# Rework of how the second half's normalised input is prepared (`next_h`): loads, staging depth, buffers used, and its place in the schedule

A Trainium2 kernel in Tile, reviewed for correctness before it was run.

## The reference

~~~python
import jax, jax.numpy as jnp
from jax import lax
import numpy as np
D_MODEL = 1024
BATCH = 1
SEQ = 1024
DEPTH = 1
GLA_HEADS = 4
GLA_DK = 128
GLA_DV = 256
GLA_RANK = 16
GLA_TAU = 16.0
GLA_CHUNK = 64
GLA_QK = GLA_HEADS * GLA_DK
GLA_V = GLA_HEADS * GLA_DV
SGU_GROUPS = 8
SGU_CH = D_MODEL // SGU_GROUPS
SGU_W = SGU_GROUPS * SGU_CH
SGU_CHUNK = 128
PEER_HEADS = 8
PEER_NKEYS = 128
PEER_NEXP = PEER_NKEYS * PEER_NKEYS
PEER_DQ = 256
PEER_TOPK = 16
PEER_BLOCK = 128
EPS = 1e-6
IN_SIZES = (GLA_QK, GLA_QK, GLA_V, GLA_V, GLA_RANK, SGU_W, SGU_W, D_MODEL, D_MODEL)
IN_WIDTH = sum(IN_SIZES)
IN_SPLITS = [int(s) for s in np.cumsum(IN_SIZES)[:-1]]
kernel_name = 'hybrid_gla_gmlp_peer_adaln'
def rms_norm(x, w):
    xf = x.astype(jnp.float32)
    y = xf * lax.rsqrt(jnp.mean(xf * xf, axis=-1, keepdims=True) + EPS)
    return (y * w.astype(jnp.float32)).astype(x.dtype)
def layer_norm(x, w, b):
    xf = x.astype(jnp.float32)
    mu = jnp.mean(xf, axis=-1, keepdims=True)
    xc = xf - mu
    y = xc * lax.rsqrt(jnp.mean(xc * xc, axis=-1, keepdims=True) + EPS)
    return (y * w.astype(jnp.float32) + b.astype(jnp.float32)).astype(x.dtype)
def modulate(h, shift, scale):
    return h * (1 + scale[:, None, :]) + shift[:, None, :]
def gla_chunked(q, k, v, log_a):
    B, T, H, dk = q.shape
    dv = v.shape[-1]
    C = GLA_CHUNK
    N = T // C
    f32 = jnp.float32
    def to_chunks(t):
        return t.astype(f32).reshape(B, N, C, H, t.shape[-1]).transpose(1, 0, 3, 2, 4)
    qc, kc, vc, lac = to_chunks(q) * dk ** -0.5, to_chunks(k), to_chunks(v), to_chunks(log_a)
    G = jnp.cumsum(lac, axis=-2)
    G_last = G[..., -1:, :]
    q_dec = qc * jnp.exp(G)
    k_inv = kc * jnp.exp(-G)
    k_tail = kc * jnp.exp(G_last - G)
    mask = jnp.tril(jnp.ones((C, C), dtype=bool))
    A = jnp.where(mask, jnp.einsum('nbhik,nbhjk->nbhij', q_dec, k_inv), 0.0)
    o_intra = jnp.einsum('nbhij,nbhjv->nbhiv', A, vc)
    def step(S, inp):
        qd, kt, vv, gl = inp
        o = jnp.einsum('bhik,bhkv->bhiv', qd, S)
        S = S * jnp.exp(gl)[..., 0, :, None] + jnp.einsum('bhjk,bhjv->bhkv', kt, vv)
        return S, o
    S0 = jnp.zeros((B, H, dk, dv), f32)
    _, o_inter = lax.scan(step, S0, (q_dec, k_tail, vc, G_last))
    o = o_intra + o_inter
    return o.transpose(1, 0, 3, 2, 4).reshape(B, T, H, dv).astype(q.dtype)
def spatial_gating(u, v, w_s, b_s, ln_w, ln_b):
    B, T, _ = v.shape
    N = T // SGU_CHUNK
    v = layer_norm(v, ln_w, ln_b)
    vg = v.reshape(B, N, SGU_CHUNK, SGU_GROUPS, SGU_CH)
    mask = jnp.tril(jnp.ones((SGU_CHUNK, SGU_CHUNK), dtype=bool))
    w = jnp.where(mask[None], w_s, 0)
    s = jnp.einsum('gij,bnjgc->bnigc', w, vg) + b_s.T[None, None, :, :, None]
    return u * s.reshape(B, T, SGU_W)
def peer(h, w_q, keys1, keys2, expert_down, expert_up):
    B, T, D = h.shape
    H, K = PEER_HEADS, PEER_TOPK
    q = jnp.einsum('btd,dq->btq', h, w_q).reshape(B, T, H, 2, PEER_DQ // 2)
    s1 = jnp.einsum('bthc,kc->bthk', q[..., 0, :], keys1).astype(jnp.float32)
    s2 = jnp.einsum('bthc,kc->bthk', q[..., 1, :], keys2).astype(jnp.float32)
    v1, i1 = lax.top_k(s1, K)
    v2, i2 = lax.top_k(s2, K)
    cand = (v1[..., :, None] + v2[..., None, :]).reshape(B, T, H, K * K)
    cidx = (i1[..., :, None] * PEER_NKEYS + i2[..., None, :]).reshape(B, T, H, K * K)
    top_s, pos = lax.top_k(cand, K)
    idx = jnp.take_along_axis(cidx, pos, axis=-1)
    g = jax.nn.softmax(top_s, axis=-1).astype(h.dtype)
    nb = (B * T) // PEER_BLOCK
    xb = h.reshape(nb, PEER_BLOCK, D)
    ib = idx.reshape(nb, PEER_BLOCK, H * K)
    gb = g.reshape(nb, PEER_BLOCK, H * K)
    def block(args):
        xx, ii, gg = args
        u = expert_down[ii]
        a = jax.nn.gelu(jnp.einsum('pd,ped->pe', xx, u), approximate=False)
        vv = expert_up[ii]
        return jnp.einsum('pe,ped->pd', gg * a, vv)
    return lax.map(block, (xb, ib, gb)).reshape(B, T, D)
def setup_inputs(seed: int = 0) -> dict:
    key = jax.random.key(seed)
    ks = jax.random.split(key, 24)
    f32 = jnp.float32
    L, D = DEPTH, D_MODEL
    def nrm(k, shape, scale):
        return jax.random.normal(k, shape, f32) * scale
    return {
        'x': nrm(ks[0], (BATCH, SEQ, D), 1.0),
        'c': nrm(ks[1], (BATCH, D), 1.0),
        'w_ada': nrm(ks[2], (L, D, 6 * D), 0.5 * D ** -0.5),
        'b_ada': nrm(ks[3], (L, 6 * D), 0.02),
        'norm1_w': 1.0 + nrm(ks[4], (L, D), 0.02),
        'w_in': nrm(ks[5], (L, D, IN_WIDTH), D ** -0.5),
        'w_alpha_up': nrm(ks[6], (L, GLA_RANK, GLA_QK), GLA_RANK ** -0.5),
        'b_alpha': nrm(ks[7], (L, GLA_QK), 0.1),
        'gla_norm_w': 1.0 + nrm(ks[8], (L, GLA_V), 0.02),
        'sgu_ln_w': 1.0 + nrm(ks[9], (L, SGU_W), 0.02),
        'sgu_ln_b': nrm(ks[10], (L, SGU_W), 0.02),
        'sgu_w': nrm(ks[11], (L, SGU_GROUPS, SGU_CHUNK, SGU_CHUNK), 0.5 * SGU_CHUNK ** -0.5),
        'sgu_b': 1.0 + nrm(ks[12], (L, SGU_GROUPS, SGU_CHUNK), 0.02),
        'w_out': nrm(ks[13], (L, D, D), D ** -0.5),
        'norm2_w': 1.0 + nrm(ks[14], (L, D), 0.02),
        'peer_w_q': nrm(ks[15], (L, D, PEER_HEADS * PEER_DQ), D ** -0.5),
        'peer_keys1': nrm(ks[16], (L, PEER_NKEYS, PEER_DQ // 2), (PEER_DQ // 2) ** -0.5),
        'peer_keys2': nrm(ks[17], (L, PEER_NKEYS, PEER_DQ // 2), (PEER_DQ // 2) ** -0.5),
        'peer_down': nrm(ks[18], (L, PEER_NEXP, D), D ** -0.5),
        'peer_up': nrm(ks[19], (L, PEER_NEXP, D), D ** -0.5),
        'final_norm_w': 1.0 + nrm(ks[20], (D,), 0.02),
    }
def reference(x, c, w_ada, b_ada, norm1_w, w_in, w_alpha_up, b_alpha, gla_norm_w,
              sgu_ln_w, sgu_ln_b, sgu_w, sgu_b, w_out, norm2_w, peer_w_q, peer_keys1,
              peer_keys2, peer_down, peer_up, final_norm_w):
    B, T, D = x.shape
    silu_c = jax.nn.silu(c)
    for l in range(DEPTH):
        mod = jnp.einsum('bd,de->be', silu_c, w_ada[l]) + b_ada[l]
        shift1, scale1, gate1, shift2, scale2, gate2 = jnp.split(mod, 6, axis=-1)
        h = modulate(rms_norm(x, norm1_w[l]), shift1, scale1)
        proj = jnp.einsum('btd,de->bte', h, w_in[l])
        q, k, v, r, a_lr, su, sv, g_a, g_b = jnp.split(proj, IN_SPLITS, axis=-1)
        z = jnp.einsum('btr,rk->btk', a_lr, w_alpha_up[l]) + b_alpha[l]
        log_a = jax.nn.log_sigmoid(z.astype(jnp.float32)) / GLA_TAU
        o = gla_chunked(q.reshape(B, T, GLA_HEADS, GLA_DK), k.reshape(B, T, GLA_HEADS, GLA_DK),
                        v.reshape(B, T, GLA_HEADS, GLA_DV), log_a.reshape(B, T, GLA_HEADS, GLA_DK))
        o = rms_norm(o, gla_norm_w[l].reshape(GLA_HEADS, GLA_DV)).reshape(B, T, GLA_V)
        o_gla = o * jax.nn.silu(r)
        o_sgu = spatial_gating(jax.nn.gelu(su, approximate=False), jax.nn.gelu(sv, approximate=False),
                               sgu_w[l], sgu_b[l], sgu_ln_w[l], sgu_ln_b[l])
        merged = jax.nn.sigmoid(g_a) * o_gla + jax.nn.sigmoid(g_b) * o_sgu
        y = jnp.einsum('bte,ed->btd', merged, w_out[l])
        x = x + gate1[:, None, :] * y
        h2 = modulate(rms_norm(x, norm2_w[l]), shift2, scale2)
        y2 = peer(h2, peer_w_q[l], peer_keys1[l], peer_keys2[l], peer_down[l], peer_up[l])
        x = x + gate2[:, None, :] * y2
    return rms_norm(x, final_norm_w)
_drawn_inputs = setup_inputs
def setup_inputs(seed=0):
    import zlib
    import numpy as np
    out = dict(_drawn_inputs(seed))
    spreads = {}
    factors = {'b_ada': 4.254,
     'norm1_w': 8.0,
     'b_alpha': 8.0,
     'gla_norm_w': 8.0,
     'sgu_ln_w': 8.0,
     'sgu_ln_b': 8.0,
     'sgu_b': 8.0,
     'norm2_w': 8.0,
     'peer_w_q': 8.0,
     'peer_keys1': 8.0,
     'peer_keys2': 8.0,
     'peer_down': 8.0,
     'peer_up': 8.0,
     'final_norm_w': 2.943}
    for name, (base, spread) in spreads.items():
        noise = np.random.default_rng([zlib.crc32(name.encode()), seed]).standard_normal(out[name].shape)
        drawn = base * np.exp(spread * noise) if base else spread * noise
        out[name] = __import__('jax').numpy.asarray(drawn.astype(out[name].dtype))
    for name, factor in factors.items():
        out[name] = (out[name] * factor).astype(out[name].dtype)
    return out
~~~

## The kernel before

This version passed the check below.

Parts that the change does not touch are left out, as marked.

~~~python
from contextlib import ExitStack, nullcontext
import concourse.bass as bass
import concourse.tile as tile
from concourse import mybir
from concourse._compat import with_exitstack
F32 = mybir.dt.float32
F32R = mybir.dt.float32r
I32 = mybir.dt.int32
U32 = mybir.dt.uint32
AF = mybir.ActivationFunctionType
OP = mybir.AluOpType
PSUM = bass.MemoryType.PSUM
DRAM = bass.MemoryType.DRAM
X = mybir.AxisListType.X
P = 128
D = 1024
KD = D // P
SEQ = 1024
HALF = 512
NHALF = SEQ // HALF
BH = HALF // P
NBLK = SEQ // P
DK = 128
DV = 256
RANK = 16
TAU = 16.0
EPS = 1e-6
NK = 128
TOPK = 16
PH = 8
NSEL = PH * TOPK
KS = 8
NCS = PH * (KS - 1)
NCAND = 20
GROUPS = ((0, 1, 2, 3), (4, 5, 6, 7))
NG = len(GROUPS)
GRP = {b: (g, i) for g, bs in enumerate(GROUPS) for i, b in enumerate(bs)}
ROW0 = (0, 16, 24, 32, 40, 44, 48, 52, 56)
NC_ = 64
NT = 9
NTR = (5, 5)
EB = 2
WS = 4
WT = 5
RD = 0.62
UVC = 4
RING = (1, 0, 1, 0, 2, 0)
RING9 = (2, 0, 1, 2, 0, 2, 1, 0, 2)
AH = 7
AHD = 5
HOLD = 12
PACK = 9
SHARE = 3
RP = .84
RP2 = .84
EARLY = ((5, 0, 4), (6, 0, 4), (7, 0, 6))
LOOK = 3
LATER = ((5, 4, 8), (6, 4, 8), (7, 6, 8))
HRB = (0, 1)
EB0 = 1
SQ = False
VB = 2
RA2 = 1.3
RP3 = 1.3
DIRECT = ((3,), (), (), ())
WARM = 10
YA = True
VV = (0, 1)
DIR = 4
RR = .5
RA = 1.0
NEG = -3.0e38
TINY = 1.1754944e-38
(G_V0, G_V1, G_QK0, G_QK1, G_R0, G_R1, G_A0, G_A1, G_SU0, G_SU1, G_SV0, G_SV1, G_B0, G_B1) = range(14)
@with_exitstack
def block_kernel(ctx: ExitStack, tc: tile.TileContext, x, xT, cT, w_ada, b_ada, b_adaT, n1T, w_inp, w_alr,
# ... lines 77 to 80 left out
    const = ctx.enter_context(tc.tile_pool(name="const", bufs=1))
    dram = ctx.enter_context(tc.tile_pool(name="dram", bufs=1, space=DRAM))
    def row_ap(src):
        return src.to_broadcast([P, D])
    ident = const.tile([P, P], F32, name="ident")
    iota = const.tile([P, EB * P], F32, name="iota")
    ones = const.tile([P, P], F32, name="ones")
    ltri = const.tile([P, P], F32, name="ltri")
    lane1 = const.tile([P, 1], F32, name="lane1")
    slot1 = const.tile([P, 2], F32, name="slot1")
    bit5 = const.tile([P, 5], U32, name="bit5")
    mhalf = const.tile([P, 16], F32, name="mhalf")
    rp = ctx.enter_context(tc.tile_pool(name="rp", bufs=1))
    jp = rp.tile([P, PH, KS - 1, 16], F32, name="jp", tag="v").rearrange("p h k j -> p (h k j)")[:, :P]
# ... lines 95 to 106 left out
    ctab = const.tile([P, 4, PH], F32, name="ctab")
    nc.gpsimd.iota(ctab, pattern=[[P * PH, 4], [1, PH]], base=0, channel_multiplier=0,
                   allow_small_or_imprecise_dtypes=True)
    def load_const(name, src, shape, pool=None):
        t = (pool or const).tile(shape, F32, name=name)
# ... lines 112 to 116 left out
    keyst = const.tile([P, 2, NK], F32, name="keyst")
    ebase = const.tile([P, NT], F32, name="ebase")
    nc.gpsimd.iota(ebase, pattern=[[P, NT]], base=0, channel_multiplier=0,
                   allow_small_or_imprecise_dtypes=True)
    mod = const.tile([P, 16], F32, name="mod")
    scol = const.tile([P, KD], F32, name="scol")
    sc = const.tile([P, KD], F32, name="sc")
# ... lines 124 to 126 left out
    rows_d = dram.tile([4, D], F32, name="rows_d")
    hn_d = dram.tile([P, 2, KD, HALF], F32, name="hn_d")
    x2_d = dram.tile([NBLK, P, D], F32, name="x2_d")
    h2_g = [dram.tile([len(bs), P, D], F32, name=f"h2_d{g}") for g, bs in enumerate(GROUPS)]
    h2_d = [h2_g[GRP[b][0]][GRP[b][1]] for b in range(NBLK)]
    s_g = [dram.tile([len(bs), P, PH * 2 * NK], F32, name=f"s_d{g}") for g, bs in enumerate(GROUPS)]
    yr_d = [dram.tile([P, D], F32, name=f"yr_d{g}") for g in range(NG)]
    y_d = [dram.tile([P, D], F32, name=f"y_d{b}") for b in range(BH)]
    ncs_of = [NCS] * NBLK + [TOPK] * NG
    tsh_d = [dram.tile([P, BH, 5 * NCS + 2], F32, name=f"tsh_d{i}") for i in range(NHALF)]
    ts_d = [tsh_d[b // BH][:, b % BH] for b in range(NBLK)]
    ts_d += [dram.tile([P, 5 * TOPK + 2], F32, name=f"ts_d{g}") for g in range(NG)]
    rt = ctx.enter_context(tc.tile_pool(name="rt", bufs=1))
    cnt = rt.tile([P, NBLK + 2 * NG], F32, name="cnt")
    start = rt.tile([P, NBLK + NG], F32, name="start")
    end = rt.tile([P, NBLK + NG], F32, name="end")
    flags = [rt.tile([P, len(bs), PH], F32, name=f"flags{g}") for g, bs in enumerate(GROUPS)]
    rtok = [rt.tile([P, 1], I32, name=f"rtok{g}") for g in range(NG)]
    rcol = [rt.tile([P, len(bs)], F32, name=f"rcol{g}") for g, bs in enumerate(GROUPS)]
    dixq = [[rt.tile([P, BH, 2], I32, name=f"dix{hf}_{q}") for q in range(4)] for hf in range(NHALF)]
    dgtq = [[rt.tile([P, BH, 2], F32, name=f"dgt{hf}_{q}") for q in range(4)] for hf in range(NHALF)]
    e4 = rt.tile([P, BH + 1], F32, name="e4")
    nc.vector.memset(e4, 0.0)
    def dcol(tabs, b, h):
        return tabs[b // BH][h // 2][:, b % BH, h % 2:h % 2 + 1]
    def rstd_of(dst, ss, n, eng=nc.vector, q=1.0):
        w = dst.shape[1]
        eng.tensor_scalar(dst, ss, q / n, q * EPS, op0=OP.mult, op1=OP.add)
        nc.gpsimd.tensor_tensor(dst, dst, mhalf[:, :w], op=OP.pow)
    def split_psum(hi, lo, ps):
        nc.scalar.activation(hi, ps, AF.Identity)
        nc.vector.tensor_tensor(lo, ps, hi.bitcast(F32), op=OP.subtract)
# ... lines 159 to 172 left out
    r2 = ctx.enter_context(tc.tile_pool(name="r2", bufs=1))
    aux = ctx.enter_context(tc.tile_pool(name="aux", bufs=2, space=PSUM))
# ... lines 175 to 187 left out
    def gates(pool, ts, H, n, tag):
        dd = pool.tile([P, H, n], F32, name="dd" + tag)
# ... lines 190 to 193 left out
        sm = pool.tile([P, H], F32, name="sm" + tag)
# ... lines 195 to 197 left out
    def select16(pool, tv, ti, H, tag):
        n = H * TOPK
        cand = pool.tile([P, H, NC_], F32, name="cand" + tag)
# ... lines 201 to 204 left out
        ts = pool.tile([P, H, TOPK], F32, name="ts" + tag)
        pos = pool.tile([P, H, TOPK], U32, name="pos" + tag)
        for h in range(H):
            tops16(ts[:, h], pos[:, h], cand[:, h])
        tif = pool.tile([P, H, 2, TOPK], F32, name="tif" + tag)
# ... lines 210 to 212 left out
        sel = pool.tile([P, 2, n], F32, name="sel" + tag)
        pi = pool.tile([P, 2, n], U32, name="pi" + tag)
        pf = pool.tile([P, 2, n], F32, name="pf" + tag)
        for c in (1, 0):
            bits = pool.tile([P, n, 4], U32, name="bits" + tag)
# ... lines 218 to 229 left out
            v = pool.tile([P, H, TOPK, 8], F32, name="v" + tag)
# ... lines 231 to 242 left out
    def pack_rare(tsel, n, col, rps, tag):
        g, rk = tsel[:, 2 * n:3 * n], tsel[:, 0:n]
        nz = r2.tile([P, n], F32, name="nz" + tag, tag="dd" + tag)
        inc = r2.tile([P, n], F32, name="inc" + tag, tag="ts" + tag)
# ... lines 247 to 250 left out
        pst = rps.tile([P, 1], F32, name="aux", tag="aux")
# ... lines 252 to 255 left out
        rki = r2.tile([P, n], I32, name="rki" + tag)
# ... lines 257 to 260 left out
        th = r2.tile([P, 3 * n + 2], F32R, name="th" + tag)
        tl = r2.tile([P, 2 * n], F32R, name="tl" + tag)
# ... lines 263 to 270 left out
    def pack_half(hf, tsel, rps):
# ... lines 272 to 274 left out
        wk = rp.tile([P, 2, BH, n], F32, name="wk", tag="so", bufs=2)
# ... lines 276 to 284 left out
        pst = rps.tile([P, BH], F32, name="aux", tag="aux")
# ... lines 286 to 290 left out
        off = r2.tile([P, BH], F32, name="off")
# ... lines 292 to 294 left out
        rki = rp.tile([P, BH, n], I32, name="rki", tag="bits")
# ... lines 296 to 299 left out
        th = rp.tile([P, BH, 3 * n + 2], F32R, name="th", tag="v")
        tl = rp.tile([P, BH, 2 * n], F32R, name="tl", tag="so", bufs=2)
# ... lines 302 to 310 left out
    def route(hf, q, tsel, tv, ti):
# ... lines 312 to 318 left out
        cand = r2.tile([P, R, NCAND], F32, name="cand")
        cidx = r2.tile([P, R, NCAND], F32, name="cidx")
        tif = r2.tile([P, R, 2, KS], F32, name="tif")
# ... lines 322 to 328 left out
        ts = r2.tile([P, R, KS], F32, name="ts")
        pos = r2.tile([P, R, KS], U32, name="pos")
# ... lines 331 to 335 left out
        v = rp.tile([P, R, K1, 16], F32, name="v")
        nc.scalar.activation(v, cidx[:, :, 0:16].unsqueeze(2).to_broadcast([P, R, K1, 16]), AF.Identity)
        dd, sm = yield from gates(r2, ts, R, KS, "")
        g7 = r2.tile([P, R], F32, name="g7")
# ... lines 340 to 350 left out
        bits = rp.tile([P, R, K1, 5], U32, name="bits")
# ... lines 352 to 361 left out
    def rare(gi, rps):
# ... lines 363 to 365 left out
        inc = r2.tile([P, n], F32, name="qinc")
        tq = r2.tile([P, n + 4], F32R, name="tq")
# ... lines 368 to 370 left out
        pst = rps.tile([P, 1], F32, name="aux", tag="aux")
        nc.tensor.matmul(pst, ltri, cnt[:, col:col + 1], start=True, stop=True)
        se = r2.tile([P, 2], F32, name="qse")
# ... lines 374 to 378 left out
        lt = r2.tile([P, P], F32, name="qlt", tag="cidx")
        E = r2.tile([P, P], F32R, name="qE", tag="th")
# ... lines 381 to 383 left out
        tps = rps.tile([P, n + 4], F32, name="tpq", tag="aux")
        nc.tensor.matmul(tps, E, tq, start=True, stop=True)
        tt = r2.tile([P, n + 4], F32, name="qt")
        nc.scalar.activation(tt, tps, AF.Identity)
        r = r2.tile([P, 4], F32, name="qr")
# ... lines 389 to 392 left out
        ix = r2.tile([P, 1], I32, name="qix")
# ... lines 394 to 398 left out
        sc = rp.tile([P, 2, NK], F32, name="qsc", tag="bits")
# ... lines 400 to 403 left out
        tv = r2.tile([P, 1, 2, TOPK], F32, name="qtv")
        ti = r2.tile([P, 1, 2, TOPK], U32, name="qti")
# ... lines 406 to 409 left out
        tsel = r2.tile([P, 3 * TOPK + 2], F32, name="qtsel")
# ... lines 411 to 417 left out
    rowp = ctx.enter_context(tc.tile_pool(name="rowp", bufs=3))
    def row(name, src, spread=True):
        t = rowp.tile([P, D], F32, name=name, tag="row")
        nc.scalar.dma_start(t, row_ap(src) if spread else src)
        return t
    b4 = ctx.enter_context(tc.tile_pool(name="b4", bufs=8))
# ... lines 424 to 426 left out
    def peer_pools(tag, side, uvb, hb, pwb, ahead, eb, own):
        pl = {"ahead": ahead, "own": own, "eb": eb, "ebufs": (ahead + 1) // eb + (3 if own else 2)}
        def pool(name, bufs, **kw):
            pl[name] = pp.enter_context(tc.tile_pool(name=name + tag, bufs=bufs, side=side, **kw))
# ... lines 431 to 435 left out
        if own:
            pl["hp"] = pp.enter_context(tc.tile_pool(name="hps", bufs=2, space=PSUM))
            pl["pa1"] = pp.enter_context(tc.tile_pool(name="pa1", bufs=1, space=PSUM))
        if not shared:
            shared["pa"] = pp.enter_context(tc.tile_pool(name="pa", bufs=1, space=PSUM, side="right"))
# ... lines 441 to 443 left out
    def load_h2(b):
        if b in resident:
            return resident[b]
        h2 = late["pool"].tile([P, D], F32, name="h2l", tag="v4") if late else rowp.tile([P, D], F32, name="h2l", tag="row")
# ... lines 448 to 453 left out
    def load_block(pl, b, h2):
        hh = hl = None
        if pl["own"] or b not in HRB:
# ... lines 457 to 460 left out
            hh = ph.tile([P, D], F32R, name="hh", tag="hh")
            hl = ph.tile([P, D], F32R, name="hl", tag="hl")
# ... lines 463 to 467 left out
        th = pl["pw"].tile([P, 3 * NCS + 2], F32R, name="thl")[:, :3 * n + 2]
        tl = pl["pw"].tile([P, 2 * NCS], F32R, name="tll")[:, :2 * n]
# ... lines 470 to 474 left out
    def pair(ul, name):
        if split_pair(ul):
            tags = ("b4", "b4") if ul is b4 else ("hh", "hl")
            return [ul.tile([P, D], F32, name=name + c, tag=t) for c, t in zip("uv", tags)]
        uv = ul.tile([P, 2 * D], F32, name=name, tag="uv")
# ... lines 480 to 486 left out
    def direct_list(pl, ul, b, h, h2):
        r = pl["pq"].tile([P, 3], F32, name="rd", bufs=max(pl["ahead"], AHD) + 4)
        return pl, b, h, h2, r, gather(ul, dcol(dixq, b, h))
    def direct_dot(ent):
# ... lines 491 to 495 left out
        W = pl["pq"].tile([P, P], F32, name="Wd", tag="W", bufs=3 if pl["own"] else 2)
        nc.scalar.activation(W, ident, AF.Identity, scale=r[:, 2:3])
        yield W, uv[1]
    def entry_list(pl, ul, Ej, blk):
# ... lines 500 to 502 left out
        tps = aux.tile([P, 3 * n + 2], F32, name="tps", tag="aux")
# ... lines 504 to 506 left out
        ts_ = pq.tile([P, 3 * NCS + 2], F32, name="ts_", bufs=2 if own else 1)[:, :3 * n + 2]
        nc.scalar.activation(ts_, tps, AF.Identity)
        r = pq.tile([P, 6], F32, name="r", bufs=pl["ahead"] + 4)
        jk = pq.tile([P, NCS], F32, name="jk", bufs=2)[:, :n]
        nc.vector.scalar_tensor_tensor(jk, ts_[:, 0:n], slot1[:, 0:1], ts_[:, n:2 * n],
                                       op0=OP.is_equal, op1=OP.mult, accum_out=r[:, 0:1])
        ix = pq.tile([P, 2], I32, name="ix", bufs=pl["ahead"] + 4)
# ... lines 514 to 516 left out
        if blk[1] is None:
            flip[0] = not flip[0]
            hr = pl["ph"].tile([P, D], F32, name="hr", tag="hh" if flip[0] else "hl")
# ... lines 520 to 524 left out
        e2 = pq.tile([P, P], F32 if own else F32R, name="e2", bufs=pl["ahead"] + 2)
        nc.vector.tensor_scalar(e2, iota[:, int(lane0(b)):int(lane0(b)) + P], ts_[:, 3 * n:3 * n + 1], None, op0=OP.is_equal)
        return pl, Ej, blk, r, uv, hr, e2
    def entry_dot(ent):
        pl, Ej, (_, hh, hl, _, _), r, uv, hr, e2 = ent
        if hr is None:
            for n in range(2):
                sl = slice(n * 512, (n + 1) * 512)
                hps = pl["hp"].tile([P, 512], F32, name="hps") if pl["own"] else aux.tile([P, 512], F32, name="hps", tag="aux")
# ... lines 534 to 549 left out
        W = pl["pq"].tile([P, P], F32, name="W", tag="W", bufs=3 if pl["own"] else 2)
# ... lines 551 to 562 left out
    def split_rows(ent):
        pl, _, _, r, uv, _, e2 = ent
        rows = []
        for n in range(2):
            v = uv[1][:, n * 512:(n + 1) * 512]
            vh = pl["pc"].tile([P, 512], F32R, name="vh", bufs=VB)
            vl = pl["pc"].tile([P, 512], F32R, name="vl", bufs=VB)
# ... lines 570 to 572 left out
        return e2, rows
    def split_add(e2, rows, acc, first, last):
        for n, (vh, vl) in enumerate(rows):
            sl = slice(n * 512, (n + 1) * 512)
            nc.tensor.matmul(acc[:, sl], e2, vh, start=first, stop=False)
            nc.tensor.matmul(acc[:, sl], e2, vl, start=False, stop=last)
    def rare_rows(pl, ul, b):
# ... lines 580 to 583 left out
        W = pl["pq"].tile([P, P], F32, name="Wr", tag="e2", bufs=pl["ahead"] + 2)
# ... lines 585 to 593 left out
    def rare_keep(pl, gi, acc):
        if pl["own"]:
            kept["rare"] = pl["ph"].tile([P, D], F32, name="yrk")
            nc.scalar.activation(kept["rare"], acc, AF.Identity)
            return
        y = pl["pt"].tile([P, 2 * D], F32, name="yk", tag="uv")
# ... lines 600 to 602 left out
    def rows_keep(pl, b, acc):
# ... lines 604 to 606 left out
        kept[b] = rowp.tile([P, D], F32, name="yb", tag="row") if b > BH else pl["ph"].tile([P, D], F32, name="yb")
        nc.scalar.activation(kept[b], acc, AF.Identity)
    late = {}
    def open_late(pool):
        late["pool"] = pool
        for name, src in (("g2row", rows_d[3:4, :]), ("fw", fin_w)):
            late[name] = pool.tile([P, D], F32, name=name, tag="v4")
# ... lines 614 to 618 left out
    def finish(pl, b, acc, part=False):
# ... lines 620 to 624 left out
        if b == NBLK - 1 and ready:
            fs = pl["pq"].tile([P, 4], F32, name="fs4")
# ... lines 627 to 647 left out
        fs = pl["pq"].tile([P, 2], F32, name="fs")
# ... lines 649 to 655 left out
    def peer_prep(pl, b, h2):
        blk = load_block(pl, b, h2)
        mid = pl["pw"].tile([P, NT], F32, name="mid")
        hw = pl["pw"].tile([P, 2], F32, name="hw")
# ... lines 660 to 664 left out
    def peer_E(pl, pb, j):
# ... lines 666 to 668 left out
        ea = pl["pq"].tile([P, eb * P], F32, name="ea", bufs=1)
        E = pl["pq"].tile([P, eb * P], F32R, name="E", bufs=pl["ebufs"])
# ... lines 671 to 677 left out
    def direct_rows(t4, bs):
# ... lines 679 to 693 left out
        for k, (b, h) in enumerate(todo):
            lists(k + 1)
            await_routing((b // BH, h // 2), weighted)
            if h == 0:
                y = rowp.tile([P, D], F32, name="yd", tag="row")
            u, v = ents.pop(k)
            r = r2.tile([P, 2], F32, name="rdr", bufs=4)
# ... lines 701 to 714 left out
    def peer_stream():
# ... lines 716 to 817 left out
        for k, (b, j) in enumerate(todo):
# ... lines 819 to 832 left out
            if (b, j) in opens:
# ... lines 834 to 837 left out
                accs[b] = use[-1]["pa1" if turn else "pa"].tile([P, D], F32, name="acc")
# ... lines 839 to 866 left out
    def peer_rest(pl, pg_):
        pc, pq = pl["pc"], pl["pq"]
        nw = NBLK + 2 * NG
        cps = aux.tile([1, nw], F32, name="cps", tag="aux")
        nc.tensor.matmul(cps, ones[:, 0:1], cnt, start=True, stop=True)
        more = pc.tile([1, nw + 1], F32, name="more")
        morei = pc.tile([1, 1], I32, name="morei")
# ... lines 874 to 881 left out
        with tc.If(rest > 0):
            for b in range(NBLK):
                gi, bi = GRP[b]
                h2 = load_h2(b)
                st = pl["pt"].tile([P, 2 * D], F32, name="gs", tag="uv").rearrange("p (a k) -> p a k", k=NK)
                nc.scalar.dma_start(st.rearrange("p a k -> p (a k)"), s_g[gi][bi])
                tv = pg_.tile([P, PH, 2, TOPK], F32, name="gtv")
                ti = pg_.tile([P, PH, 2, TOPK], U32, name="gti")
# ... lines 890 to 895 left out
                id_ = pg_.tile([P, NSEL], F32, name="gid")
                nc.vector.scalar_tensor_tensor(id_, sel[:, 0], float(NK), sel[:, 1], op0=OP.mult, op1=OP.add)
                y = pl["ph"].tile([P, D], F32, name="gy", tag="hh")
                nc.vector.memset(y, 0.0)
                kc = pg_.tile([P, 1], F32, name="gkc")
                nc.vector.memset(kc, 0.0)
                with tc.For_i(0, NSEL, 1):
                    jk = pg_.tile([P, NSEL], F32, name="gjk")
                    r = pg_.tile([P, 4], F32, name="gr")
                    nc.vector.scalar_tensor_tensor(jk, iota[:, :P], kc, id_, op0=OP.is_equal, op1=OP.mult,
                                                   accum_out=r[:, 0:1])
                    ix = pg_.tile([P, 1], I32, name="gix")
# ... lines 908 to 920 left out
    class Arena:
        def __init__(self, tiles):
            self.tiles, self.off, self.have = tiles, [0] * len(tiles), {}
        def tile(self, shape, dtype, name):
            if name not in self.have:
                n = 1
# ... lines 927 to 965 left out
    with ExitStack() as pa:
        wst_p = pa.enter_context(tc.tile_pool(name="wstage", bufs=WT))
        wsp = pa.enter_context(tc.tile_pool(name="wsplit", bufs=WS))
        big = pa.enter_context(tc.tile_pool(name="big", bufs=1))
        b2 = pa.enter_context(tc.tile_pool(name="b2", bufs=5))
        sm_p = pa.enter_context(tc.tile_pool(name="small", bufs=2))
        hTh = big.tile([P, KD, HALF], F32R, name="hTh")
        hTl = big.tile([P, KD, HALF], F32R, name="hTl")
        mm = pa.enter_context(tc.tile_pool(name="mm", bufs=4, space=PSUM))
        pg = ExitStack()
        v4 = pv.enter_context(tc.tile_pool(name="v4", bufs=4, side="right"))
        s1 = pv.enter_context(tc.tile_pool(name="s1", bufs=1, side="right"))
        gl = pg.enter_context(tc.tile_pool(name="gl", bufs=2, side="right"))
        g1 = pg.enter_context(tc.tile_pool(name="g1", bufs=1, side="right"))
        gps = pg.enter_context(tc.tile_pool(name="gps", bufs=2, space=PSUM, side="right"))
        def gauxt(shape):
            return gps.tile(shape, F32, name="gaux", tag="gaux")
        amask = g1.tile([P, P], I32, name="amask")
        nc.vector.tensor_scalar(amask, jp, 0.0, None, op0=OP.is_ge)
        balt = g1.tile([P, 4], F32, name="balt")
        sgub = s1.tile([P, 8], F32, name="sgub")
        wal = b2.tile([RANK, 512], F32, name="wal", tag="b2")
        walr = b2.tile([P, KD, RANK], F32, name="walr", tag="b2")
        wst = s1.tile([P, 8, P], F32, name="wst")
        walr_h = g1.tile([P, KD, RANK], F32R, name="walr_h")
        walr_l = g1.tile([P, KD, RANK], F32R, name="walr_l")
        wal_h = g1.tile([RANK, 512], F32R, name="wal_h")
        wal_l = g1.tile([RANK, 512], F32R, name="wal_l")
        tail = {}
        def put(eng, fn, *args, **kw):
            with tc.issue_after(tail[eng]) if eng in tail else nullcontext():
                tail[eng] = getattr(getattr(nc, eng), fn)(*args, **kw).ins
        def split_const(src, hi, lo):
            put("vector", "tensor_copy", hi, src)
            put("vector", "tensor_tensor", lo, src, hi.bitcast(F32), op=OP.subtract)
        def t4(name):
            return b4.tile([P, D], F32, name=name, tag="b4")
        def t2(name, dt=F32):
            return b2.tile([P, 512], dt, name=name, tag="b2")
        def auxt(shape):
            return aux.tile(shape, F32, name="aux", tag="aux")
# ... lines 1007 to 1017 left out
        class AdaCols:
            def __init__(self, kp):
# ... lines 1020 to 1022 left out
                self.acc = gl.tile([P, 2, w2], F32, name="adc", bufs=3)
                self.ps = auxt([P, 2, 2])
                self.wa = []
                for q in range(0, KD, 2):
                    wa = t4("wada").rearrange("p (a c f) -> p a c f", a=2, c=2)
                    src = w_ada[q * P:(q + 2) * P, :].rearrange("(a p) n -> p a n", p=P)
                    for c in range(2):
                        put("sync", "dma_start", wa[:, :, c], src[:, :, c * D + kp * w2:c * D + (kp + 1) * w2])
                    self.wa += [wa[:, 0], wa[:, 1]]
            def add(self, n):
                for _ in range(n):
# ... lines 1034 to 1036 left out
                    else:
                        put("vector", "scalar_tensor_tensor", self.acc, self.wa[q], sc[:, q:q + 1], self.acc,
                            op0=OP.mult, op1=OP.add)
            def product(self, src, rhs, first, last):
                for c in range(2):
                    for j in range(2):
                        put("tensor", "matmul", self.ps[:, c, j:j + 1], src[:, c, j * P:(j + 1) * P], rhs,
                            start=first and c == 0 and j == 0, stop=last and c == 1 and j == 1)
            def products(self, qs):
                for q in qs:
                    self.product(self.wa[q], sc[:, q:q + 1], q == self.direct[0], False)
            def close(self):
                self.product(self.acc, ones[:, 0:1], not self.direct, True)
            def store(self):
                k = 2 * self.kp
                put("vector", "tensor_tensor", mod.rearrange("p (c k) -> p c k", c=2)[:, :, k:k + 2], self.ps,
                    badat.rearrange("p (c k) -> p c k", c=2)[:, :, k:k + 2], op=OP.add)
                put("vector", "scalar_tensor_tensor", scol[:, k:k + 2], mod[:, KD + k:KD + k + 2], 1.0, n1t[:, k:k + 2],
                    op0=OP.add, op1=OP.mult)
        def ada_row(c, r):
# ... lines 1057 to 1073 left out
        def rstd_row(ss, eng, rrow):
            rstd = sm_p.tile([P, BH], F32, name="rstd")
            rstd_of(rstd, ss, D, eng)
            dg = t2("dg")
            nc.vector.tensor_tensor(dg.rearrange("p (i q) -> p i q", q=P), ident.unsqueeze(1).to_broadcast([P, BH, P]),
                                    rstd.unsqueeze(2).to_broadcast([P, BH, P]), op=OP.mult)
            rps = auxt([P, HALF])
            nc.tensor.matmul(rps, ones, dg, start=True, stop=True)
            nc.scalar.activation(rrow, rps, AF.Identity)
            return rrow
        def next_h(t0):
            ss = sm_p.tile([P, 2, BH], F32, name="ss")
            for i in range(BH):
                for n in range(2):
                    xb = gl.tile([P, HALF], F32, name="xb", tag="qs")
                    with tc.issue_after(last_wt[0]):
                        nc.sync.dma_start(xb, x[t0 + i * P:t0 + (i + 1) * P, n * HALF:(n + 1) * HALF])
                    nc.scalar.activation(xb, xb, AF.Square, accum_out=ss[:, n, i:i + 1])
                yield
            nc.vector.tensor_tensor(ss[:, 0], ss[:, 0], ss[:, 1], op=OP.add)
            rrow = rstd_row(ss[:, 0], nc.vector, gl.tile([P, HALF], F32, name="rrow", tag="ktok", bufs=1))
            yield
            xts = []
            for k in range(KD + 1):
                if k < KD:
                    xts.append(gl.tile([P, HALF], F32, name="xt", tag="qs"))
                    with tc.issue_after(last_wt[0]):
                        nc.sync.dma_start(xts[k], xT[k * P:(k + 1) * P, t0:t0 + HALF])
                if k:
                    j, xt = k - 1, xts[k - 1]
                    nc.vector.scalar_tensor_tensor(xt, xt, scol[:, j:j + 1], rrow, op0=OP.mult, op1=OP.mult)
                    hi = gl.tile([P, HALF], F32R, name="hi", tag="kk")
                    lo = gl.tile([P, HALF], F32R, name="lo", tag="kt", bufs=1)
                    nc.scalar.activation(hi, xt, AF.Identity, bias=mod[:, j:j + 1])
                    nc.vector.scalar_tensor_tensor(lo, xt, mod[:, j:j + 1], hi.bitcast(F32), op0=OP.add, op1=OP.subtract)
                    for n, t in enumerate((hi, lo)):
                        nc.scalar.dma_start(hn_d[:, n, j], t.bitcast(F32))
                yield
        hlast = []
        def first_group(src, evac, aps):
            pss = [mm.tile([P, 512], F32, name="mm", tag="mm") for _ in range(4)]
            cuts = [slice(i * P, (i + 1) * P) for i in range(4)]
            xts, wts = [], {}
            del plan[:KD]
            def fetch(kp):
                st = AdaCols(kp)
                for k in (2 * kp, 2 * kp + 1):
                    wts[k] = wst_p.tile([P, 512], F32, name="wt")
                    put("sync", "dma_start", wts[k], src[:, k, :])
                return st
            for k in range(0, KD, 2):
                xt = v4.tile([P, 2, HALF], F32, name="xt", tag="v4")
                for kk in range(2):
                    put("sync", "dma_start", xt[:, kk], xT[(k + kk) * P:(k + kk + 1) * P, 0:HALF])
                    xts.append(xt[:, kk])
            st = fetch(0)
            put("sync", "dma_start", walr, w_alr)
            acc = t2("sqa")
            warm = gauxt([P, 256])
            def keep_warm(src, n=1):
                for _ in range(n):
                    put("tensor", "matmul", warm[:, :src.shape[1]], ones, src, start=True, stop=True)
            keep_warm(ones, WARM)
            for k in range(KD):
                sq = rowp.tile([P, HALF], F32, name="sq", tag="row") if k else acc
                put("scalar", "activation", sq, xts[k], AF.Square)
                if 0 < k < KD - 1:
                    keep_warm(sq[:, 0:256])
# ... lines 1142 to 1150 left out
            rstd = sm_p.tile([P, BH], F32, name="rstd")
# ... lines 1152 to 1157 left out
            keep_warm(iota, 3)
            rps = auxt([P, HALF])
            put("tensor", "matmul", rps, ones, dg, start=True, stop=True)
            rrow = t2("rrow")
            put("scalar", "activation", rrow, rps, AF.Identity)
            st.add(len(st.chain))
            keep_warm(iota, 3)
# ... lines 1165 to 1174 left out
            def low(k):
                wh = wsp.tile([P, 512], F32R, name="wh")
                wl = wsp.tile([P, 512], F32R, name="wl")
# ... lines 1178 to 1191 left out
            for ka in range(0, KD, 2):
                kb = ka + 1
                if kb == KD - 1:
                    wh7 = wsp.tile([P, 512], F32R, name="wh")
                    wl7 = wsp.tile([P, 512], F32R, name="wl")
# ... lines 1197 to 1232 left out
        S = []
        for h in range(4):
            s0 = g1.tile([P, DV], F32, name=f"S{h}_0")
            s1 = g1.tile([P, DV], F32, name=f"S{h}_1")
# ... lines 1237 to 1239 left out
        for i in range(2):
            a = g1.tile([P, 4, P], F32, name=f"at{i}")
# ... lines 1242 to 1251 left out
        def weights_ahead(n):
            while plan and len(made) < n:
# ... lines 1254 to 1259 left out
                wt = wst_p.tile([P, 512], F32, name="wt")
                last_wt[:] = [nc.sync.dma_start(wt, src[:, k, :]).ins]
                wh = wsp.tile([P, 512], F32R, name="wh")
                wl = wsp.tile([P, 512], F32R, name="wl")
# ... lines 1264 to 1269 left out
        for hf in range(NHALF):
# ... lines 1271 to 1276 left out
            def stream(srcs, body, evac, npsum=4, post=None, again=False):
                pss = [mm.tile([P, 512], F32, name="mm", tag="mm") for _ in range(npsum)]
# ... lines 1279 to 1286 left out
                for i in range(npsum):
                    evac(i, pss[i])
            def group(src, evac, feat, post=None):
                def body(k, ws, pss, n):
                    wh, wl = ws[0]
                    cuts = [slice(i * P, (i + 1) * P) for i in range(4)]
                    if feat:
                        mm3s([(pss[i], wh[:, cs], wl[:, cs], hTh[:, k], hTl[:, k], True) for i, cs in enumerate(cuts)], n)
                    else:
                        mm3s([(pss[i], hTh[:, k, cs], hTl[:, k, cs], wh, wl, False) for i, cs in enumerate(cuts)], n)
                stream([src], body, evac, post=post)
            last_vt = []
            us = [None] * BH
# ... lines 1300 to 1302 left out
            bst = sm_p.tile([P, BH, 2, 6], F32, name="bst")
            last_sv = []
            def ev_sv(c):
                def f(i, ps):
                    if c == 0:
                        vh[i] = v4.tile([P, D], F32, name="svg", tag="v4")
# ... lines 1309 to 1317 left out
            def ev_v(c):
                def f(i, ps):
                    if c == 0:
                        vt[i] = v4.tile([P, D], F32, name="vt", tag="v4")
# ... lines 1322 to 1324 left out
            if hf == NHALF - 1:
                qdir.add(direct_rows(t4, range(DIR)))
            aps = gauxt([RANK, HALF])
            if hf:
                group(w_inp[G_V0], ev_v(0), False)
# ... lines 1330 to 1333 left out
            if hf == 0:
                with tc.issue_after(hlast[0]):
                    nc.scalar.dma_start(wst, wsT)
                for g in range(8):
                    nc.gpsimd.affine_select(out=wst[:, g], in_=wst[:, g], pattern=[[1, P]], compare_op=OP.is_ge, fill=0.0,
                                            base=0, channel_multiplier=-1)
                for c, r in ((2, 0), (4, 1), (3, 2), (5, 3)):
                    qa.add(ada_row(c, r))
                qa.add(next_h(HALF))
            alh = t2("alh", F32R)
# ... lines 1344 to 1349 left out
            for h in range(4):
                zps = gauxt([P, HALF])
                hs = slice(h * P, (h + 1) * P)
                mm3(zps, wal_h[:, hs], wal_l[:, hs], alh[:RANK], all_[:RANK], True, True)
                bh = balt[:, h:h + 1]
                za = t2("za")
                G = g1.tile([P, HALF], F32, name=f"G{h}")
                zi = nc.scalar.activation(za, zps, AF.Abs, bias=bh).ins
                nc.vector.tensor_scalar(G, zps, bh, 0.0, op0=OP.add, op1=OP.min)
                zas.append(za)
                G16.append(G)
            with tc.issue_after(zi):
                for za in zas:
                    zi = nc.scalar.activation(za, za, AF.Exp, scale=-1.0).ins
            with tc.issue_after(zi):
                for za in zas:
                    zi = nc.scalar.activation(za, za, AF.Ln, bias=1.0).ins
            zlast[:] = [zi]
            sso = sm_p.tile([P, BH, 4], F32, name="sso")
# ... lines 1369 to 1371 left out
            def ev_qk(hp):
                def f(i, ps):
# ... lines 1374 to 1377 left out
                    if i < 2:
                        eG = t2("eG")
                        with tc.issue_after(last_vt[0]):
                            nc.scalar.activation(eG, G, AF.Exp, scale=1.0 / TAU)
                        e4 = v4c(eG)
                        qs = gl.tile([P, HALF], F32, name="qs")
                        q1 = gl.tile([P, 4, 64], F32, name="q1")
                        q4 = v4c(qs)
                        nc.vector.scalar_tensor_tensor(q4[:, :, 0], p4[:, :, 0], DK ** -0.5, e4[:, :, 0], op0=OP.mult, op1=OP.mult)
                        nc.vector.scalar_tensor_tensor(q1, p4[:, :, 1], DK ** -0.5, e4[:, :, 1], op0=OP.mult, op1=OP.mult)
                        nc.vector.tensor_tensor(q4[:, :, 1], q1, last(0), op=OP.mult)
                        qk[h] = [qs, q1]
                    else:
                        kk = gl.tile([P, 4, 3, 64], F32, name="kk")
                        kt = gl.tile([P, HALF], F32, name="kt", bufs=1)
                        k4 = v4c(kt)
                        G3 = G.rearrange("p (c s) -> p c s", s=64)
                        dt_ = t2("dt")
# ... lines 1396 to 1408 left out
            def gla_head(h):
# ... lines 1410 to 1413 left out
                ktok = gl.tile([P, 4, P], F32, name="ktok", bufs=1)
# ... lines 1415 to 1422 left out
                for p in range(4):
# ... lines 1424 to 1432 left out
                    jk = gl.tile([P, DV], F32, name="jk", bufs=1)
# ... lines 1434 to 1436 left out
            for h in range(4):
# ... lines 1438 to 1440 left out
                eg = sm_p.tile([P, 4, 3], F32, name=f"egl{h}")
# ... lines 1442 to 1460 left out
            rso = sm_p.tile([P, BH, 4], F32, name="rso")
# ... lines 1462 to 1495 left out
            def mix(c):
                for i in range(BH):
                    sps = mm.tile([P, 4, P], F32, name="sps", tag="mm")
# ... lines 1499 to 1507 left out
            if hf == 0:
                with tc.issue_after(last_sv[0]):
                    nc.scalar.activation(wst, wst, AF.Identity, scale=0.5)
                    nc.scalar.activation(sgub, sgub, AF.Identity, scale=0.5)
            with tc.issue_after(hlast[0]):
                lnw = row("lnw", ln_w)
                lnb = row("lnb", ln_b)
            qm.drain()
            def gate_norm():
                for i in range(BH):
                    mv = sm_p.tile([P, 2], F32, name="mv")
                    nc.vector.bn_aggr(mv, bst[:, i].rearrange("p a b -> p (a b)"))
                    rs = sm_p.tile([P, 1], F32, name="lrs")
                    rstd_of(rs, mv[:, 1:2], 1.0)
                    yield
                    nc.vector.scalar_tensor_tensor(vh[i], vh[i], mv[:, 0:1], lnw, op0=OP.subtract, op1=OP.mult)
                    yield
                    nc.vector.scalar_tensor_tensor(vh[i], vh[i], rs, lnb, op0=OP.mult, op1=OP.add)
# ... lines 1526 to 1529 left out
            for c in range(2):
# ... lines 1531 to 1535 left out
            def transp(src, i, c, within=False):
                tps = gauxt([P, 4, P]) if within else mm.tile([P, 4, P], F32, name="tps", tag="mm")
                for kk in range(4):
                    k = 4 * c + kk
                    nc.tensor.transpose(tps[:, kk], src[:, k * P:(k + 1) * P], ident)
                sl = slice(i * P, (i + 1) * P)
                split_psum(hTh[:, 4 * c:4 * c + 4, sl], hTl[:, 4 * c:4 * c + 4, sl], tps)
            def turned(rows, *icks):
                return {k: (lambda ics=ics: [transp(rows[i], i, c, True) for i, c in ics]) for k, *ics in icks}
            inner = hf == 0
            group(w_inp[G_B0], ev_b(0), False)
            group(w_inp[G_B1], ev_b(1), False, post=turned(ot, *((4 + i, (i, 0)) for i in range(BH))) if inner else None)
            if not inner:
                for i in range(BH):
                    for c in range(2):
                        transp(ot[i], i, c)
            g1row = row("g1row", rows_d[0:1, :])
            rate["p"] = RP2
            rate["r"] = RA2
            x2 = [None] * BH
            xr = [None] * BH
            def w_out_part(p, post=None):
                for i in range(2 * p, 2 * p + 2):
                    x2[i] = t4("x2")
                    xr[i] = t4("xr")
                    nc.scalar.dma_start(xr[i], x[t0 + i * P:t0 + (i + 1) * P, :])
                def body(k, ws, pss, n):
                    cuts = [slice((2 * p + m // 2) * P, (2 * p + m // 2 + 1) * P) for m in range(4)]
                    mm3s([(pss[m], hTh[:, k, cs], hTl[:, k, cs], *ws[m % 2], False) for m, cs in enumerate(cuts)], n)
                def ev(m, ps):
                    i, sl = 2 * p + m // 2, slice(m % 2 * 512, (m % 2 + 1) * 512)
# ... lines 1567 to 1569 left out
            def h2_part(p):
                for i in range(2 * p, 2 * p + 2):
# ... lines 1572 to 1574 left out
                    s2 = sm_p.tile([P, 1], F32, name="s2")
                    nc.scalar.activation(h2, x2[i], AF.Square, accum_out=s2)
                    rs2 = sm_p.tile([P, 1], F32, name="rs2")
                    rstd_of(rs2, s2, D)
# ... lines 1579 to 1614 left out
            tsel = r2.tile([P, BH, 3 * NCS + 2], F32, name="tsel")
# ... lines 1616 to 1627 left out
            def s_part(qt_of, q, i, defer=None):
                b, a0 = blks[i], 4 * q
                if q not in tvi:
                    tvi[q] = (r2.tile([P, 2 * BH, 2, KS], F32, name="tv", bufs=2),
                              r2.tile([P, 2 * BH, 2, KS], U32, name="ti", bufs=2))
# ... lines 1633 to 1635 left out
                so = rp.tile([P, 512], F32, name="so", bufs=2)
# ... lines 1637 to 1677 left out
    peer_rest(use[-1], Arena([use[0]["pt"].tile([P, 2 * D], F32, name="gen", tag="uv") for _ in range(3)]))
# ... lines 1679 to 1681 left out
_INS = ["x", "xT", "cT", "w_ada", "b_ada", "b_adaT", "n1T", "w_inp", "w_alr", "w_al", "b_alT", "gla_w", "ln_w", "ln_b", "wsT",
# ... lines 1683 to 1714 left out
def kernel(**inputs):
# ... lines 1716 to 1723 left out
    for name in _INS:
        a = _np.ascontiguousarray(host[name])
        arrays[f"in_{name}_dram"] = a
        args.append(nc.dram_tensor(f"in_{name}_dram", a.shape, _mybir.dt.from_np(a.dtype), kind="ExternalInput").ap())
    args.append(nc.dram_tensor("out_0_dram", (1, SEQ, D), _mybir.dt.float32, kind="ExternalOutput").ap())
# ... lines 1729 to 1733 left out
~~~

## The change

The change prepares the second half's normalised, modulated input later in the first half, after the gate groups. There it does not compete with the GLA heads for their buffers. Loads become whole 4 KiB rows and pairs of `xT` blocks, fetched ahead into the `rowp` ring. The scale, round, remainder and store of each block sit in successive steps, so no engine has to wait on a result produced in the same step. The arithmetic and the `hn_d` layout stay as they were.

~~~diff
--- before.py
+++ after.py
@@ -1081,34 +1081,49 @@
             nc.tensor.matmul(rps, ones, dg, start=True, stop=True)
             nc.scalar.activation(rrow, rps, AF.Identity)
             return rrow
         def next_h(t0):
-            ss = sm_p.tile([P, 2, BH], F32, name="ss")
-            for i in range(BH):
-                for n in range(2):
-                    xb = gl.tile([P, HALF], F32, name="xb", tag="qs")
-                    with tc.issue_after(last_wt[0]):
-                        nc.sync.dma_start(xb, x[t0 + i * P:t0 + (i + 1) * P, n * HALF:(n + 1) * HALF])
-                    nc.scalar.activation(xb, xb, AF.Square, accum_out=ss[:, n, i:i + 1])
-                yield
-            nc.vector.tensor_tensor(ss[:, 0], ss[:, 0], ss[:, 1], op=OP.add)
-            rrow = rstd_row(ss[:, 0], nc.vector, gl.tile([P, HALF], F32, name="rrow", tag="ktok", bufs=1))
+            ss = sm_p.tile([P, BH], F32, name="ss")
+            def fetch(name, shape, src):
+                t = rowp.tile(shape, F32, name=name, tag="row")
+                with tc.issue_after(last_wt[0]):
+                    nc.sync.dma_start(t, src)
+                return t
+            def rows(i):
+                return fetch("xb", [P, D], x[t0 + i * P:t0 + (i + 1) * P, :])
+            def pair_of(k):
+                t = fetch("xt", [P, 2, HALF], xT[k * P:(k + 2) * P, t0:t0 + HALF].rearrange("(a p) t -> p a t", p=P))
+                return [t[:, 0], t[:, 1]]
+            xb = rows(0)
             yield
             xts = []
-            for k in range(KD + 1):
-                if k < KD:
-                    xts.append(gl.tile([P, HALF], F32, name="xt", tag="qs"))
-                    with tc.issue_after(last_wt[0]):
-                        nc.sync.dma_start(xts[k], xT[k * P:(k + 1) * P, t0:t0 + HALF])
-                if k:
-                    j, xt = k - 1, xts[k - 1]
-                    nc.vector.scalar_tensor_tensor(xt, xt, scol[:, j:j + 1], rrow, op0=OP.mult, op1=OP.mult)
-                    hi = gl.tile([P, HALF], F32R, name="hi", tag="kk")
-                    lo = gl.tile([P, HALF], F32R, name="lo", tag="kt", bufs=1)
-                    nc.scalar.activation(hi, xt, AF.Identity, bias=mod[:, j:j + 1])
-                    nc.vector.scalar_tensor_tensor(lo, xt, mod[:, j:j + 1], hi.bitcast(F32), op0=OP.add, op1=OP.subtract)
-                    for n, t in enumerate((hi, lo)):
-                        nc.scalar.dma_start(hn_d[:, n, j], t.bitcast(F32))
+            for i in range(BH):
+                ahead = rows(i + 1) if i + 1 < BH else None
+                if ahead is None:
+                    xts += pair_of(0)
+                yield
+                nc.scalar.activation(xb, xb, AF.Square, accum_out=ss[:, i:i + 1])
+                xb = ahead
+            rrow = rstd_row(ss, nc.vector, gl.tile([P, HALF], F32, name="rrow", tag="ktok", bufs=1))
+            for _ in range(2):
+                yield
+            his, los = [], []
+            for s in range(KD + 3):
+                if s > 2:
+                    for n, t in enumerate((his[s - 3], los[s - 3])):
+                        nc.scalar.dma_start(hn_d[:, n, s - 3], t.bitcast(F32))
+                if 1 < s < KD + 2:
+                    j = s - 2
+                    los.append(gl.tile([P, HALF], F32R, name="lo", tag="qs"))
+                    nc.vector.scalar_tensor_tensor(los[j], xts[j], mod[:, j:j + 1], his[j].bitcast(F32), op0=OP.add, op1=OP.subtract)
+                if 0 < s < KD + 1:
+                    j = s - 1
+                    his.append(gl.tile([P, HALF], F32R, name="hi", tag="kk"))
+                    nc.scalar.activation(his[j], xts[j], AF.Identity, bias=mod[:, j:j + 1])
+                if s < KD:
+                    if s % 2 == 0 and s + 2 < KD:
+                        xts += pair_of(s + 2)
+                    nc.vector.scalar_tensor_tensor(xts[s], xts[s], scol[:, s:s + 1], rrow, op0=OP.mult, op1=OP.mult)
                 yield
         hlast = []
         def first_group(src, evac, aps):
             pss = [mm.tile([P, 512], F32, name="mm", tag="mm") for _ in range(4)]
@@ -1338,9 +1353,8 @@
                     nc.gpsimd.affine_select(out=wst[:, g], in_=wst[:, g], pattern=[[1, P]], compare_op=OP.is_ge, fill=0.0,
                                             base=0, channel_multiplier=-1)
                 for c, r in ((2, 0), (4, 1), (3, 2), (5, 3)):
                     qa.add(ada_row(c, r))
-                qa.add(next_h(HALF))
             alh = t2("alh", F32R)
             all_ = t2("all_", F32R)
             split_psum(alh[:RANK], all_[:RANK], aps)
             smask = t2("smask")
@@ -1526,8 +1540,10 @@
                     yield
             qm.add(gate_norm())
             for gid, ev in ((G_R0, ev_r(0)), (G_R1, ev_r(1)), (G_A0, ev_a(0)), (G_A1, ev_a(1))):
                 group(w_inp[gid], ev, False)
+            if hf == 0:
+                qa.add(next_h(HALF))
             for c in range(2):
                 group(w_inp[G_SU0 + c], ev_su(c), False)
                 qm.drain()
                 mix(c)
~~~

## The check

The check is the build for the chip, then a run in the instruction-level simulator with its race detector on. The run must end, and the outputs must be finite and agree with the reference within bounds. The ways it can end:

A. it passes
B. a data race: two accesses to the same memory (SBUF, PSUM or DRAM) that nothing orders, a PSUM bank conflict among them
C. a semaphore race: a wait that different increments can meet, or an increment or clear that is not ordered with a wait and can change what the wait sees
D. deadlock or hang: instructions wait on each other for ever, whether the build finds the cycle, the simulator stops, or the run times out
E. NaN or inf turns up in an output or on the way
F. wrong values: finite, but they differ from the reference by more than the check allows
G. a read of memory that was never written or still holds another tile's data, or an access out of bounds
H. the build refuses the kernel: no space, an operand or instruction that the hardware rules do not allow, or a check of the builder such as low-precision accumulation
I. the chip stops the program with an error

## The review, before the run

**Row ring (`rowp`, tag "row", 3 slots).** This place deserves the least trust, because `next_h` now shares the ring with `lnw`, `lnb` and `g1row`.
- The first-write order inside `next_h` is xb0, xb1, xb2, xb3, pair0, pair2, pair4, pair6.
- xb(i+1) is fetched one step before xb(i) is squared, so two are live.
- pair4 is fetched at s=2. pair0's last reader is `los[1]` at s=3, so pair0, pair2 and pair4 make three live tiles.
- pair6 is fetched at s=4, after pair0's last reader. pair2, pair4 and pair6 again make three.
- `lnw` and `lnb` may still be held when xb0 arrives. Their readers in `gate_norm` depend on `vh`, `mv` and `rs`, and on nothing from `next_h`. A fetch then only waits, at the latest until the `qm.drain()` after SU0.
- `g1row` is freed by the w_out evacuation, which also needs nothing from `next_h`. Each pair is freed by its own scale, round and remainder chain. No cycle appears, only delay.

**Order on the sync queue.** `with tc.issue_after(last_wt[0])` ties each fetch to a weight load traced earlier. That load waits on the 5 `wst_p` slots and, through the splits, on the 4 `wsp` slots per tag, hence on earlier matmuls. Later weight loads have no edge back to the fetch. This is safe.

**Pipeline indices, s = 0..10.**
- `xts[s]` is scaled for s=0..7, `his[s-1]` is written for s=1..8, `los[s-2]` for s=2..9, and the stores of s-3 run for s=3..10.
- All eight blocks pass every stage once, and each reader is traced after its writer.
- `pair_of(s + 2)` runs at s=0, 2 and 4. With pair 0 fetched beforehand, `xts` reaches eight entries, always before use.

**Two-slot tags in `gl`.**
- `hi` in "kk": `his[j]` is stored at s=j+3, and that store is traced ahead of the write of `his[j+2]` in the same step.
- `lo` in "qs": `los[j]` is stored at s=j+3, and `los[j+2]` is written at s=j+4.
- `rrow` holds the single "ktok" slot until s=7. The first half's GLA work appears to be drained before `gate_norm`, and the second half's comes later.
- "kk" holds 768 floats and "qs" 512, so the 512-float tiles fit. No tag grows, so SBUF space is unchanged.

**Statistics.** `ss` is now `[P, BH]`, with one `accum_out` column per 1024-wide row. This replaces two half sums and an add. `rstd_row` divides by D as before, and all four columns are written before it reads them. The rounding differs only in the last bits.

**Layouts.** `"(a p) t -> p a t"` puts block k in `t[:, 0]` and block k+1 in `t[:, 1]`, matching `scol[:, s:s + 1]` and `mod[:, j:j + 1]`. `hn_d[:, n, s - 3]` receives hi then lo, as before. The float32r views and bitcasts are the old ones.

**PSUM.** `rstd_row` still takes one `aux` bank, with `start=True, stop=True`, evacuated at once. Tile orders it against other users of the bank.

**Completion before the second half.** The load of `hn_d` must be traced after all stores, and the lines at the top of the `hf` loop are not shown. `next_h` has 18 steps. SU0, SU1, B0 and B1 alone give 32 k-steps, and w_out and the query projection follow. A drain before the reload is the natural reading, since the earlier version needed the same order. If the only drain came earlier, pumping should still finish the generator. If neither held, the second half would read unwritten DRAM.

**`rows_d`.** The `ada_row` generators keep their place in the queue, with nothing new ahead of them. The rows that `g1row` reads are written no later than before.

**Races.** All buffers are Tile tiles, the DRAM ones included. In-place writes on `xts` and `xb` go through tracked views.

Chances: A 87%, B 1%, C 1%, D 5%, E 1%, F 1%, G 2%, H 2%, I 0%.

Forecast: A

## The result

The version passed the check. It also gave the right result on a Trainium2 chip.

## Which parts matter

Each of these was run through the same check:

- the change without its part at lines 1085 to 1110 (from `ss = sm_p.tile([P, 2, BH], F32, name="ss")`) of the kernel before: passed the check
- the change without its part at lines 1342 to 1342 (from `qa.add(next_h(HALF))`) of the kernel before: passed the check
- the change without its part at lines 1530 to 1530 (from `for c in range(2):`) of the kernel before: produced NaN or inf ("NonfiniteError: hn_d_105 has 65536 nan elements, 100%")

## Why

**`hn_d` is filled before the second half uses it.** In the code shown, only `next_h` writes `hn_d`. The run with the new `qa.add(next_h(HALF))` left out settles that this call is essential. The old call is gone there, so nothing fills the buffer, and the check stops with "hn_d_105 has 65536 nan elements, 100%". 65536 is 128 × 512, the size of one `[P, HALF]` block, and none of it was written.

The complete version passes, so the stores were in place before the reload. The generator has 1 + 4 + 2 + 11 = 18 steps. SU0, SU1, B0 and B1 give 32 k-steps, with more groups after them. The exact pumping and draining lie in lines left out.

**The pipeline covers all eight blocks.** `for s in range(KD + 3)` gives s = 0..10. Scale runs at s = 0..7, `his` at 1..8, `los` at 2..9 and the stores at 3..10. A range of `KD + 2` would lose the store of block 7 and leave part of `hn_d` unwritten (not run).

**The two-slot tags "kk" and "qs" suffice.** `his[j]` is written at s = j+1, read by `los[j]` at j+2 and stored at j+3. `his[j+2]` needs its slot at j+3, and `if s > 2:` puts the store first in the step. `los[j]` is stored at j+3, and `los[j+2]` comes at j+4.

The store and the `hi` activation both issue from the scalar engine. With the `his` write placed before the stores, the write would come earlier in code order. The slot's holder would have its last reader later on the same engine. That is a wait cycle unless the scheduler moved the store forward (not run).

**The three-slot `rowp` ring suffices.** The tiles are xb0 to xb3, then pairs 0, 2, 4 and 6. The last reader of pair 0 is `los[1]` at s = 3. Pair 4 arrives at s = 2 as the third live tile, and pair 6 at s = 4, when pair 0 is finished. A `[P, D]` row and a `[P, 2, HALF]` pair are both 1024 floats, so the slot does not grow. In the code shown, `lnw` and `lnb` are read only by `gate_norm`, whose operands do not come from `next_h`. A fetch can be delayed by them but cannot close a cycle.

**The numbers are unchanged in substance.** Each entry of `ss` holds the sum of squares of one full row, where two half sums were added before. `rearrange("(a p) t -> p a t", p=P)` puts block k in `t[:, 0]` and block k+1 in `t[:, 1]`, matching `scol[:, s:s + 1]` and `mod[:, j:j + 1]`.

**The other two partial runs.**
- The old body at the new place passes, so the rewritten body is not needed for correctness there.
- With the old call kept, `next_h` is queued twice and both passes write the same values to `hn_d`. That also passes, so the extra, earlier queueing did no harm in that run of the check.

The evidence does not settle how far the early copy overlapped the GLA heads, how much slack remains before the reload, or whether the change is faster.

## On a chip

The result was also right on a Trainium2 chip, so the result of that run is not in doubt. The skill page on DMA says that one queue does not order a DMA that reads what an earlier DMA wrote and that only the full completion count does; the store and reload of `hn_d` rest on the waits Tile generates for that. Nothing shown says how often the chip run was repeated, or gives a time.

## The review in hindsight

The forecast was right. The deciding step for the slots was that the readers which free a tile need nothing from the write that waits for its slot: each pair is freed by its own scale, round and remainder chain, and `lnw` and `lnb` by `gate_norm`, so there is no cycle, only delay. The other was the table of s = 0..10, which shows all eight blocks stored.

The review also named the dependence that the partial run confirms: "If neither held, the second half would read unwritten DRAM." It left the completion of the generator as likely rather than shown, which was fair, since the lines that pump and drain the queue are left out. The check reports such a read as NaN, which is letter E. The review gave E 1% and G 2% and did not say which of the two covers this mechanism.

For the "ktok" slot it relied on GLA work that "appears to be drained". The run that keeps the early call passes as well, so that run gives no sign that correctness needs this drain. How far the early copy really overlapped the GLA heads is not shown.

## What to carry to other kernels

When a producer that runs as a queued generator is moved, check first that it is still queued, and that it runs to its end before its consumer reads. The run without the new call failed on an unwritten buffer, while queueing it twice or keeping the old body did not fail. For a staged rewrite, list the first and last step of each stage over the whole range, and count live tiles per tag at every step against its slots.
